# A change to a kernel

A Trainium2 kernel in Tile for eight cores. Each change is traced through the code before it is run; then its result is given, and at the end why.

## The inputs

From the reference program:

~~~python
D_MODEL = 2048
BATCH = 1
SEQ = 256
DEPTH = 1
CHUNK = 64
Q_BLOCK = 128
ROPE_THETA = 10000.0
NORM_EPS = 1e-6
N_HEADS = 16
N_KV_HEADS = 4
HEAD_DIM = 128
ATTN_WIDTH = N_HEADS * HEAD_DIM
KV_WIDTH = N_KV_HEADS * HEAD_DIM
TOPK_MAX = 256
N_IDX_HEADS = 16
IDX_DIM = 64
SSM_EXPAND = 2
SSM_WIDTH = SSM_EXPAND * D_MODEL
SSM_HEAD_DIM = 64
SSM_HEADS = SSM_WIDTH // SSM_HEAD_DIM
SSM_GROUPS = 8
SSM_STATE = 128
CONV_WIDTH = 4
CONV_CH = SSM_WIDTH + 2 * SSM_GROUPS * SSM_STATE
D_FF = -(-8 * D_MODEL // (3 * 256)) * 256
IN_SIZES = (ATTN_WIDTH, KV_WIDTH, KV_WIDTH, N_IDX_HEADS * IDX_DIM, IDX_DIM, N_IDX_HEADS, SSM_WIDTH, CONV_CH, SSM_HEADS)
IN_COLS = sum(IN_SIZES)
kernel_name = 'hybrid_dsa_ssd_block'
_drawn_inputs = setup_float32
def setup_float32(seed: int = 0) -> dict:
    key = jax.random.key(0)
    ks = jax.random.split(key, 20)
    f32 = jnp.float32
    L = DEPTH
    def nrm(k, shape, fan_in):
        return jax.random.normal(k, shape, f32) * (fan_in ** -0.5)
    def gain(k, shape):
        return 1.0 + 0.02 * jax.random.normal(k, shape, f32)
    dt0 = jnp.exp(jax.random.uniform(ks[8], (L, SSM_HEADS), f32, minval=math.log(1e-3), maxval=math.log(1e-1)))
    return {
        'x': jax.random.normal(ks[0], (BATCH, SEQ, D_MODEL), f32),
        'w_in': nrm(ks[1], (L, D_MODEL, IN_COLS), D_MODEL),
        'w_gate': nrm(ks[2], (L, D_MODEL, 2 * D_MODEL), D_MODEL),
        'w_attn_branch': nrm(ks[3], (L, ATTN_WIDTH, D_MODEL), ATTN_WIDTH),
        'w_ssm_branch': nrm(ks[4], (L, SSM_WIDTH, D_MODEL), SSM_WIDTH),
        'w_out': nrm(ks[5], (L, D_MODEL, D_MODEL), D_MODEL),
        'conv_w': nrm(ks[6], (L, CONV_WIDTH, CONV_CH), CONV_WIDTH),
        'conv_b': 0.02 * jax.random.normal(ks[7], (L, CONV_CH), f32),
        'dt_bias': dt0 + jnp.log(-jnp.expm1(-dt0)),
        'a_log': jnp.log(jax.random.uniform(ks[9], (L, SSM_HEADS), f32, minval=1.0, maxval=16.0)),
        'd_skip': 1.0 + 0.1 * jax.random.normal(ks[10], (L, SSM_HEADS), f32),
        'g_ssm_norm': gain(ks[11], (L, SSM_WIDTH)),
        'g_mix': gain(ks[12], (L, D_MODEL)),
        'g_ffn': gain(ks[13], (L, D_MODEL)),
        'w_ffn_in': nrm(ks[14], (L, D_MODEL, 2 * D_FF), D_MODEL),
        'w_ffn_out': nrm(ks[15], (L, D_FF, D_MODEL), D_FF),
        'g_final': gain(ks[16], (D_MODEL,)),
    }
def setup_float32(seed=0):
    import zlib
    import numpy as np
    out = dict(_drawn_inputs(seed))
    spreads = {}
    factors = {'conv_b': 3.793, 'g_ssm_norm': 5.338, 'g_ffn': 4.174, 'g_final': 2.904}
    for name, (base, spread) in spreads.items():
        noise = np.random.default_rng([zlib.crc32(name.encode()), seed]).standard_normal(out[name].shape)
        drawn = base * np.exp(spread * noise) if base else spread * noise
        out[name] = __import__('jax').numpy.asarray(drawn.astype(out[name].dtype))
    for name, factor in factors.items():
        out[name] = (out[name] * factor).astype(out[name].dtype)
    return out
def setup_inputs():
    return {k: jnp.asarray(v).astype(jnp.bfloat16) for k, v in setup_float32(0).items()}
~~~

## The kernel

This version passes the check below. Parts that the changes do not touch are left out, as marked.

~~~python
import numpy as np
from contextlib import ExitStack
from concourse import mybir
import concourse.bass as bass
ACT = mybir.ActivationFunctionType
ALU = mybir.AluOpType
AX = mybir.AxisListType
BF = mybir.dt.bfloat16
F32 = mybir.dt.float32
SH = ("core_a", "core_b", "hbm")
GROUP = [list(range(8))]
EPS = 1e-6
NEG = -1e30
SENT = -3e38
O_K, O_V, O_QI, O_KI, O_Z, O_X, O_DT = 2048, 2560, 3072, 4096, 4176, 8272, 14416
def input_shard_spec():
    return {
        "w_attn_branch": (None, None, SH),
        "w_ssm_branch": (None, SH, None),
        "w_out": (None, None, SH),
        "w_ffn_out": (None, SH, None),
        "dt_bias": (None, SH),
        "a_log": (None, SH),
        "d_skip": (None, SH),
        "g_ssm_norm": (None, SH),
        "g_ffn": (None, SH),
    }
def _bf16(a):
    import ml_dtypes
    return np.ascontiguousarray(a).astype(ml_dtypes.bfloat16)
def _rope_table(dim):
    t = np.arange(256, dtype=np.float32)
    inv = (10000.0 ** (-np.arange(0, dim, 2, dtype=np.float32) / dim)).astype(np.float32)
    ang = t[:, None] * inv[None, :]
    cs = np.stack([np.cos(ang), np.sin(ang)], 1).astype(np.float32)
    return np.ascontiguousarray(cs.reshape(2, 128, 2, dim // 2).transpose(1, 0, 2, 3)).reshape(128, -1)
def kernel(tc, ins, outs):
# ... lines 38 to 40 left out
    W = {k: v[0] for k, v in ins.items() if len(v.shape) == 3}
    x = W["x"]
    V, S, G, T = nc.vector, nc.scalar, nc.gpsimd, nc.tensor
# ... lines 44 to 69 left out
    with ExitStack() as es:
        P = es.enter_context(tc.sbuf_pool(name="sb", bufs=1))
        PS = es.enter_context(tc.psum_pool(name="ps", bufs=1))
        alias = {"hn": "zs", "h20": "rl0", "h21": "rl1", "dg": "rl0", "mt10": "it1", "mt11": "wk", "mt2": "it2", "red0": "rb", "red1": "qr", "hhi": "irot", "hlo": "iT", "h2s": "qb", "yt0": "rkv", "yt1": "visb", "lmt": "kvall", "hres": "isc", "hT": "isum"}
        def sb(name, shape, dt=BF, tag=None, bufs=1):
            return P.tile(shape, dt, name=name, tag=tag or alias.get(name, name), bufs=bufs)
        def mm():
            return PS.tile([128, 512], F32, name="mm", tag="mm", bufs=4)
        def aux(dt=F32):
            return PS.tile([128, 512 if dt == F32 else 1024], dt, name="aux", tag="aux", bufs=4)
        def send(dst, src, **kw):
            send2([(dst, src)], **kw)
        turn = [0]
        def send2(pairs, **kw):
            dsts = [d for d, _ in pairs]
            stream = ("even", "odd")[turn[0] % 2]
            turn[0] += 1
            with tc.collective(replica_groups=GROUP, shared_outs=dsts, sems=len(pairs), stream=stream) as cc:
                incs = [cc.remote_dma_broadcast_einops(d, src, remote_sem=cc.sems[i], **kw)
                        for i, (d, src) in enumerate(pairs)]
                for i, d in enumerate(dsts):
                    cc.wait_inc(cc.sems[i], incs[i], acquire=[d])
        es.enter_context(tc.manual_schedule())
        SYNC = mybir.DependencyInfo(mybir.DependencyClass.Sync, mybir.DependencyReason.DATA)
# ... lines 94 to 97 left out
        def xload(j, q):
            (nc.sync, nc.scalar)[j].dma_start(out=xnt[:, j, q * 512:(q + 1) * 512],
                                              in_=x[j * 128:(j + 1) * 128, q * 512:(q + 1) * 512])
# ... lines 101 to 117 left out
        gate, skip = [None], [0]
        def wdma(dst, src):
            d = nc.sync.dma_start(out=dst, in_=src)
            if gate[0] is not None and skip[0] > 0:
                skip[0] -= 1
            elif gate[0] is not None:
                tc.add_manual_dep(d.ins, gate[0].ins.name, SYNC, reason="exchange first")
                gate[0] = None
            if len(hist) >= 4:
                tc.add_manual_dep(d.ins, hist[-4].ins.name, SYNC, reason="bounded prefetch")
            hist.append(d)
        NS = 10
        count = [0]
        def slot():
            n = count[0]
            count[0] += 1
            return P.tile([128, 4224], BF, name=f"ws{n}", tag=f"W{n % NS}")
        def load(nk, nc_, parts):
            t = slot()[:, 0:nk * nc_].rearrange("p (k c) -> p k c", k=nk)
            for k0, k1, c0, c1, src in parts:
                wdma(t[:, k0:k1, c0:c1], src)
            return t
        def sl_(r, c, n, h=4, d0=0):
            st = 16 // h
            return [(k, k + st, d0, d0 + n, r[:, k:k + st, bass.ds(c, n)]) for k in range(0, 16, st)]
        def full(r):
            return [(k, k + 4, 0, 256, r[:, k:k + 4, :]) for k in range(0, 16, 4)]
        wq = slot()[:, 0:4096].rearrange("p (k c) -> p k c", k=16)
        for q in range(4):
# ... lines 147 to 193 left out
        V.memset(xr[:, :, 0:3], 0.0)
        wps = mm()
        for _ in range(8):
            T.matmul(wps[:], warm[:, 0:128], warm[:], start=True, stop=True)
        vp = aux(BF)
        T.transpose(vp[0:128, 0:16], gmx[:], ident[0:16, 0:16])
        vt0 = sb("vt0", [128, 16], F32)
        V.tensor_copy(vt0[:], vp[:, 0:16])
        xT = sb("xT", [128, 16, 256], tag="XT")
        ssq4 = sb("ssq4", [128, 2, 2], F32)
        junkt = sb("junkt", [128, 4, 1024], tag="YS")
        def xtr(q):
            for hf in range(2):
                tp = aux(BF)
                for j in range(2):
                    for kk in range(2):
# ... lines 210 to 218 left out
        def xsq(j, hf, eng):
            src = xnt[:, j, hf * 1024:(hf + 1) * 1024]
            if eng is S:
                S.activation(junkt[:, 2 * j + hf, :], src, ACT.Square, accum_out=ssq4[:, hf, j:j + 1])
            else:
                V.scalar_tensor_tensor(junkt[:, 2 * j + hf, :], src, 1.0, src, ALU.mult, ALU.mult,
                                       accum_out=ssq4[:, hf, j:j + 1])
        def tokmm(w, c0, c1, ks, dst, kmajor=True):
            jk = [(j, k) for k in ks for j in range(2)] if kmajor else [(j, k) for j in range(2) for k in ks]
            for j, k in jk:
                T.matmul(dst(j), xT[:, k, j * 128:(j + 1) * 128], w[:, k, c0:c1], start=(k == 0), stop=(k == 15))
        def chmm(wt, ps, xx):
            fs = []
            for b in range(2):
                for k in range(16):
                    fs.append(lambda b=b, k=k: T.matmul(
                        ps[:, b * 256:(b + 1) * 256], wt[:, k, b * 128:(b + 1) * 128], xx[:, k, :],
                        start=(k == 0), stop=(k == 15)))
            return fs
        def run(fs, n=99):
            for _ in range(min(n, len(fs))):
                fs.pop(0)()
        pA = [mm() for _ in range(2)]
        def qmm(q):
            tokmm(wq, 0, 256, range(4 * q, 4 * q + 4), lambda j: pA[j][:, 0:256])
        xtr(0)
        xtr(1)
# ... lines 246 to 261 left out
        for j in range(2):
            V.tensor_scalar(dg[:, j, :], ident, rinv[:, j:j + 1], None, ALU.mult)
        px = mm()
        x01 = chmm(wx01, px, xT)
        run(x01, 14)
        vt = sb("vt", [128, 36], F32)
        vp2 = aux(BF)
        T.transpose(vp2[0:128, 0:36], vecs[0:36, :], ident[0:36, 0:36])
        rp = aux()
        for j in range(2):
            T.matmul(rp[:, j * 128:(j + 1) * 128], onesf[:], dg[:, j, :], start=True, stop=True)
        run(x01)
        rb = sb("rb", [128, 256], F32)
        V.tensor_copy(rb[:], rp[:, 0:256])
# ... lines 276 to 280 left out
        def cwt(w, b):
            c = 6 + 4 * w + b if b < 4 else 22 + 2 * w + (b - 4)
            return vt[:, c:c + 1]
        qb = sb("qb", [128, 2, 256])
        for j in range(2):
            S.activation(qb[:, j, :], pA[j][:, 0:256], ACT.Copy, scale=rinv[:, j:j + 1])
        xa = sb("xa", [128, 6, 256], tag="xa")
        def convA(b0, ps, raw=True):
            if not raw:
                S.activation(xr[:, b0:b0 + 2, 3:259], ps[:].rearrange("p (b t) -> p b t", b=2), ACT.Copy)
            else:
                V.tensor_tensor(xr[:, b0:b0 + 2, 3:259], ps[:].rearrange("p (b t) -> p b t", b=2),
                                rb[:].unsqueeze(1).broadcast_to([128, 2, 256]), ALU.mult)
            c0 = sb("c0", [128, 2, 256], F32, bufs=3)
            for b in range(2):
                S.activation(c0[:, b, :], xr[:, b0 + b, 3:259], ACT.Copy, scale=cwt(3, b0 + b))
            return c0
        def convBs(b0, c0, w):
            t = sb("cp", [128, 2, 256], F32, bufs=2)
            for b in range(2):
                S.activation(t[:, b, :], xr[:, b0 + b, w:w + 256], ACT.Copy, scale=cwt(w, b0 + b))
            G.tensor_tensor(c0[:], c0[:], t[:], ALU.add)
        def convB(b0, c0):
            for w in range(3):
                for b in range(2):
                    V.scalar_tensor_tensor(c0[:, b, :], xr[:, b0 + b, w:w + 256], cwt(w, b0 + b), c0[:, b, :],
                                           ALU.mult, ALU.add)
        def convC(b0, c0):
            for b in range(2):
                S.activation(xa[:, b0 + b, :], c0[:, b, :], ACT.Silu, bias=cbias[:, b0 + b:b0 + b + 1])
        xTn = sb("xTn", [128, 16, 256], tag="XN")
        def norm(ks, eng):
            for k in ks:
                eng.tensor_tensor(xTn[:, k, :], xT[:, k, :], rb[:], ALU.mult)
# ... lines 315 to 317 left out
        scr = sb("scr", [128, 3584], F32, tag="YS")
        def rope(dst, src, nh, tab):
            n = 2 * nh * 64 * 2
            t1 = scr[:, 0:n].rearrange("p (j g d) -> p j g d", j=2, d=64)
            t2 = scr[:, 768:768 + n].rearrange("p (j h two d) -> p j h two d", j=2, h=nh, two=2)
            G.tensor_tensor(t1, src.rearrange("p j (g d) -> p j g d", d=64),
                            tab[:, :, 0, :].unsqueeze(2).broadcast_to([128, 2, 2 * nh, 64]), ALU.mult)
            s5 = src.rearrange("p j (h two d) -> p j h two d", two=2, d=64)
            sbq = tab[:, :, 1, :].unsqueeze(2).broadcast_to([128, 2, nh, 64])
            G.tensor_tensor(t2[:, :, :, 0, :], s5[:, :, :, 1, :], sbq, ALU.mult)
            G.tensor_tensor(t2[:, :, :, 1, :], s5[:, :, :, 0, :], sbq, ALU.mult)
            t15 = t1.rearrange("p j (h two) d -> p j h two d", two=2)
            d5 = dst.rearrange("p j (h two d) -> p j h two d", two=2, d=64)
            G.tensor_tensor(d5[:, :, :, 0, :], t15[:, :, :, 0, :], t2[:, :, :, 0, :], ALU.subtract)
            G.tensor_tensor(d5[:, :, :, 1, :], t15[:, :, :, 1, :], t2[:, :, :, 1, :], ALU.add)
        qr = sb("qr", [128, 2, 256])
        norm(range(10, 16), G)
        pB = mm()
        tokmm(wi, 0, 128, range(16), lambda j: pB[:, j * 216:j * 216 + 128], False)
        tokmm(wi, 128, 216, range(16), lambda j: pB[:, j * 216 + 128:(j + 1) * 216], False)
        pB3 = pB[:, 0:432].rearrange("p (j c) -> p j c", j=2)
        it1 = sb("it1", [128, 2, 6, 32], F32)
# ... lines 340 to 369 left out
        S.activation(aneg[:], dtbf[:, 1, :], ACT.Exp)
        px2 = mm()
        x23 = chmm(wx23, px2, xT)
        run(x23, 16)
        it = aux(BF)
        iT = sb("iT", [128, 2, 256])
        for j in range(2):
            for b in range(2):
                T.transpose(it[:, b * 256 + j * 128: b * 256 + (j + 1) * 128], irot[:, j, b * 128:(b + 1) * 128], ident)
        V.tensor_copy(iT[:], it[:, 0:512].rearrange("p (b t) -> p b t", b=2))
        run(x23, 5)
        isc = sb("isc", [128, 2, 256], F32)
        for j in range(2):
            rls = []
            for h in range(2):
                pd = aux()
                T.matmul(pd[:, 0:256], iT[64 * h:64 * h + 64, 0, j * 128:(j + 1) * 128],
                         iT[64 * h:64 * h + 64, 1, :], start=True, stop=True)
# ... lines 388 to 390 left out
            V.tensor_scalar(isc[:, j, :], rls[0][:], widx[:, j, 0:1], None, ALU.mult)
            gate[0] = V.scalar_tensor_tensor(isc[:, j, :], rls[1][:], widx[:, j, 1:2], isc[:, j, :], ALU.mult, ALU.add)
        run(x23)
        isum = sb("isum", [128, 2, 256], F32)
        send(isum[:], isc[:], rearrange="R (S a) j s -> S (a R) j s")
        rope(qr[:], qb[:], 2, ra)
        skip[0] = 2
# ... lines 398 to 418 left out
        c23 = convA(2, px2)
        pac = aux()
        def ac_matmuls():
            T.matmul(pac[:, 0:16], trif, aa[:].rearrange("p j h -> p (j h)"), start=True, stop=False)
            T.matmul(pac[:, 8:16], onesf[:], aa[:, 0, :], start=False, stop=True)
            T.matmul(pac[0:8, 128:256], aa[:, 0, :], trif, start=True, stop=True)
            T.matmul(pac[0:8, 256:384], aa[:, 0, :], onesf[:], start=True, stop=False)
            T.matmul(pac[0:8, 256:384], aa[:, 1, :], trif, start=False, stop=True)
        pkv = mm()
        for j in range(2):
            for k in range(16):
# ... lines 430 to 437 left out
        kvall = sb("kvall", [128, 8, 2, 128])
        send(kvall[:], kvs[:], repeat="R p j d -> S p R j d")
        nac = sb("nac", [128, 2, 8], F32)
        V.tensor_scalar(nac[:], pac[:, 0:16].rearrange("p (j h) -> p j h", j=2), -1.0, None, ALU.mult)
# ... lines 442 to 448 left out
        V.tensor_tensor(ac72[64:72, :], ac[:], lo1[:], ALU.subtract)
        Em = sb("Em", [128, 8, 384], tag="XNAT")
        def decay(h):
            pe = aux()
            T.matmul(pe[:, 0:256], selb[:, h, :], ac72[:], start=True, stop=False)
            T.matmul(pe[:, 0:128], ident, negm, start=False, stop=True)
            T.matmul(pe[:, 256:384], selb[:, h, :], ac72[:, 128:256], start=True, stop=False)
            T.matmul(pe[:, 256:384], ident, negm, start=False, stop=True)
            S.activation(Em[:, h, 0:256], pe[:, 0:256], ACT.Exp, bias=nac[:, 0, h:h + 1])
            S.activation(Em[:, h, 256:384], pe[:, 256:384], ACT.Exp, bias=nac[:, 1, h:h + 1])
        pz = mm()
        z01 = chmm(wz01, pz, xTn)
        run(z01, 12)
        pis = mm()
        for j in range(2):
            T.matmul(pis[0:32, 0:256], rsum[:, j, :], isum[:, j, :], start=(j == 0), stop=(j == 1))
        pbc = mm()
        bc = chmm(wbc, pbc, xTn)
        for h in range(8):
            decay(h)
            if h in (1, 3, 5):
                convBs(0, c01, h // 2)
            run(z01, 4)
            if not z01:
                run(bc, 4)
        run(bc)
        wf = []
        nf = [0]
        def ldf(n):
            for _ in range(n):
                p = nf[0]
                nf[0] += 1
                g, k0 = p // 4, 4 * (p % 4)
                if p % 3 == 0:
                    wf.append(slot()[:, 0:4224].rearrange("p (k c) -> p k c", c=352))
                o = (p % 3) * 4
                wdma(wf[-1][:, o:o + 4, :], wfr[:, k0:k0 + 4, bass.ds(pid * 704 + ((g % 2) * 5632 + (g // 2) * 352), 352)])
# ... lines 486 to 493 left out
        mask = sb("mask", [128, 2, 256])
        send(mask[:], mb[:], repeat="R (a j) s -> S (R a) j s", sizes={"a": 16})
        kv2 = sb("kv2", [128, 2, 2, 128])
        V.tensor_copy(kv2[:], kvall[:, bass.ds(kvh * 2, 2), :, :])
        gt = sb("gt", [128, 4, 256])
        yz = sb("yz", [128, 4, 256])
        ys = [sb(f"ys{t}", [128, 4, 128]) for t in range(2)]
        spa = sb("spa", [128, 4, 2048], tag="YS")
        def ssmPE(t):
            pv = aux()
            for b in range(4):
                for hh in range(2):
                    h = 2 * b + hh
                    o = pv[64 * hh:64 * hh + 64, b * 128:(b + 1) * 128]
                    T.matmul(o, xdt[:, 0, h, :], Em[:, h, t * 128:(t + 1) * 128], start=True, stop=(t == 0))
                    if t == 1:
                        T.matmul(o, xdt[:, 1, h, :], Em[:, h, 256:384], start=False, stop=True)
            return pv
        def ssmV(t, pv):
            yd = sb("yd", [128, 4, 128], bufs=2)
            tt = slice(t * 128, (t + 1) * 128)
            for b in range(4):
                V.scalar_tensor_tensor(yd[:, b, :], xa[:, b, tt], dsk[:, b:b + 1], pv[:, b * 128:(b + 1) * 128],
                                       ALU.mult, ALU.add)
            V.tensor_tensor(yz[:, :, tt], yd[:], zs[:, :, tt], ALU.mult)
            sq = sb("sq", [128, 4, 128], bufs=2)
            S.activation(sq[:], yz[:, :, tt], ACT.Square)
            return sq
        def ssmN(t, sq):
            pq_ = aux()
            for b in range(4):
                T.matmul(pq_[:, 0:128], onesb[:], sq[:, b, :], start=(b == 0), stop=(b == 3))
            rg = sb("rg", [128, 128], F32, bufs=2)
            S.activation(rg[:], pq_[:, 0:128], ACT.Ln, bias=epsb[:], scale=1.0 / 512)
            S.activation(rg[:], rg[:], ACT.Exp, scale=-0.5)
            return rg
        def ssmY(t, rg):
            for b in range(4):
                V.scalar_tensor_tensor(ys[t][:, b, :], yz[:, b, t * 128:(t + 1) * 128], gnrm[:, b:b + 1], rg[:],
                                       ALU.mult, ALU.mult)
        def ssmb(t):
            for n in range(4):
                po = mm()
                for k in range(4):
                    T.matmul(po[:], ys[t][:, k, :], wb[k // 2][:, k % 2, n * 512:(n + 1) * 512], start=(k == 0), stop=(k == 3))
                if n == 0 or n == 2 and t == 0:
                    V.tensor_copy(spa[:, t, n * 512:(n + 1) * 512], po[:])
                else:
                    gate[0] = S.activation(spa[:, t, n * 512:(n + 1) * 512], po[:], ACT.Copy)
        def sav(t):
            return spa[:, 2 + t, :].rearrange("p (r n) -> p r n", r=8)
        mT = [[sb(f"mT{t}{f}", [128, 128]) for f in range(2)] for t in range(2)]
        mt1 = [sb(f"mt1{t}", [128, 2, 128], F32) for t in range(2)]
        mt2 = sb("mt2", [128, 2, 128], F32)
        def fv(ap, o=0):
            return ap[:, o:o + 256].rearrange("p (f t) -> p f t", f=2)
        S.preload_act_table_set("silu_and_others")
        zs = sb("zs", [128, 4, 256], tag="zs")
        convB(2, c23)
        cbc = convA(4, pbc, False)
        convB(4, cbc)
        S.activation(zs[:, 0:2, :], pz[:].rearrange("p (b t) -> p b t", b=2), ACT.Silu)
        convC(0, c01)
        convC(2, c23)
        pz2 = mm()
        z23 = chmm(wz23, pz2, xTn)
        run(z23, 8)
        tq = aux(BF)
        qkT = sb("qkT", [128, 3, 256])
        for j in range(2):
# ... lines 564 to 566 left out
        S.activation(qkT[:], tq[:, 0:768].rearrange("p (h t) -> p h t", h=3), ACT.Copy)
        run(z23)
        lgs = []
        for j in range(2):
            lg = aux()
            n = 128 * (j + 1)
            for h in range(2):
# ... lines 574 to 578 left out
        S.preload_act_table_set("natural_log_exp_and_others")
        pg0 = mm()
        g0 = chmm(wg0, pg0, xTn)
        run(g0, 10)
        pg = aux()
        T.matmul(pg[:, 0:256], xa[:, 4, 0:128], xa[:, 5, :], start=True, stop=True)
        T.matmul(pg[:, 256:384], xa[:, 4, 128:256], xa[:, 5, 128:256], start=True, stop=True)
# ... lines 586 to 590 left out
        for j in range(2):
# ... lines 592 to 599 left out
            for h in range(2):
                S.activation(pr[:, h, 0:n], lm[:, h, 0:n], ACT.Exp, bias=nmx[:, h:h + 1], accum_out=sm[:, h:h + 1])
            prs.append((pr, sm))
        for h in range(8):
            (V if h < 6 else G).tensor_tensor(Em[:, h, :], Em[:, h, :], gm[:], ALU.mult)
        run(g0, 6)
        xdt = sb("xdt", [128, 2, 8, 64])
        for j in range(2):
            xp = aux(BF)
            for b in range(4):
                T.transpose(xp[:, b * 128:(b + 1) * 128], xa[:, b, j * 128:(j + 1) * 128], ident)
            V.tensor_tensor(xdt[:, j], xp[:, 0:512].rearrange("p (h c) -> p h c", h=8),
                            dt[:, j, :].unsqueeze(2).broadcast_to([128, 8, 64]), ALU.mult)
        for j in range(2):
# ... lines 614 to 617 left out
            for h in range(2):
                V.tensor_scalar(pr[:, h, 0:n], pr[:, h, 0:n], rs[:, h:h + 1], None, ALU.mult)
        pg1 = mm()
        def gate1(t):
            return [lambda b=b, k=k: T.matmul(
                pg1[:, t * 256 + b * 128:t * 256 + (b + 1) * 128], wg1[:, k, b * 128:(b + 1) * 128],
                xTn[:, k, t * 128:(t + 1) * 128], start=(k == 0), stop=(k == 15)) for b in range(2) for k in range(16)]
        run(gate1(0))
        run(g0, 8)
        pv0 = ssmPE(0)
        sq0 = ssmV(0, pv0)
        pv1 = ssmPE(1)
        ptp = aux(BF)
        for j in range(2):
            for h in range(2):
                for sblk in range(j + 1):
                    o = h * 384 + (j * 128 if sblk == 0 else 256)
                    T.transpose(ptp[:, o:o + 128], prs[j][0][:, h, sblk * 128:(sblk + 1) * 128], ident)
        pT = sb("pT", [128, 2, 384])
        V.tensor_copy(pT[:], ptp[:, 0:768].rearrange("p (h t) -> p h t", h=2))
        run(g0)
        g1 = gate1(1)
        run(g1, 4)
        rg0 = ssmN(0, sq0)
        sq1 = ssmV(1, pv1)
        ssmY(0, rg0)
        ya = sb("ya", [128, 2, 256])
        py = aux()
        for h in range(2):
            T.matmul(py[:, h * 256:(h + 1) * 256], kv2[:, 1, 0, :], pT[:, h, 0:256], start=True, stop=False)
            T.matmul(py[:, h * 256 + 128:(h + 1) * 256], kv2[:, 1, 1, :], pT[:, h, 256:384], start=False, stop=True)
        gate[0] = S.activation(ya[:], py[:].rearrange("p (h t) -> p h t", h=2), ACT.Copy)
        yaT = sb("yaT", [128, 8, 2, 256], tag="XT")
        send(yaT[:], ya[:], repeat="R p h t -> S p R h t")
        skip[0] = 3
        wo = load(16, 256, full(wor))
        ldf(1)
        run(g1, 20)
        ssmY(1, ssmN(1, sq1))
        run(g1)
        S.preload_act_table_set("silu_and_others")
        ssmb(0)
        send(sav(0), spa[:, 0, :].rearrange("p (s n) -> p s n", s=8), rearrange="R p S n -> S p R n")
        ldf(2)
        ssmb(1)
        S.activation(gt[:, 0:2, :], pg0[:].rearrange("p (b t) -> p b t", b=2), ACT.Tanh, scale=0.5)
        for t in range(2):
            S.activation(gt[:, 2:4, t * 128:(t + 1) * 128], fv(pg1, t * 256), ACT.Tanh, scale=0.5)
        send(sav(1), spa[:, 1, :].rearrange("p (s n) -> p s n", s=8), rearrange="R p S n -> S p R n")
        red = [sb(f"red{t}", [128, 256 - 128 * t]) for t in range(2)]
        def reduce(t):
            with nc.allow_low_precision("sum of bf16 partials, accumulated in fp32"):
                V.tensor_reduce(red[t][:], sav(t)[:, :, 0:256 - 128 * t].rearrange("p r n -> p n r"), AX.X, ALU.add)
        def ssmg(t, f0, f1, src):
            V.scalar_tensor_tensor(mt2[:, f0:f1, :], gt[:, 2 + f0:2 + f1, t * 128:(t + 1) * 128], 1.0, src,
                                   ALU.add, ALU.mult)
        def redT(t):
            pm = aux(BF)
            nf = 2 - t
            for f in range(nf):
                T.transpose(pm[:, f * 128:(f + 1) * 128], red[t][:, f * 128:(f + 1) * 128], ident)
            ssmg(t, 0, nf, pm[:, 0:128 * nf].rearrange("p (f t) -> p f t", t=128))
        def attn(t, mid):
            for f in range(2):
                pbr = aux()
                for k in range(16):
                    if (f, k) in mid:
                        mid[f, k]()
                    T.matmul(pbr[:, 0:128], wa[:, k, f * 128:(f + 1) * 128],
                             yaT[:, k // 2, k % 2, t * 128:(t + 1) * 128], start=(k == 0), stop=(k == 15))
                if f == 1:
                    merge(t, 0)
                V.scalar_tensor_tensor(mt1[t][:, f, :], gt[:, f, t * 128:(t + 1) * 128], 1.0, pbr[:, 0:128],
                                       ALU.add, ALU.mult)
        def merge(t, f):
            gate[0] = V.tensor_tensor(mT[t][f][:], mt1[t][:, f, :], mt2[:, f, :], ALU.add)
        reduce(0)
        attn(0, {(1, 10): lambda: redT(0)})
        merge(0, 1)
        ldf(1)
        reduce(1)
        def sum1():
            pm1 = mm()
            for r in range(8):
                T.matmul(pm1[:, 0:128], sav(1)[:, r, 128:256], ident, start=(r == 0), stop=(r == 7))
            ssmg(1, 1, 2, pm1[:, 0:128].unsqueeze(1))
        attn(1, {(1, 1): sum1, (1, 12): lambda: redT(1)})
        merge(1, 1)
        xcp = aux(BF)
        for j in range(2):
            for f in range(2):
                T.transpose(xcp[:, f * 256 + j * 128: f * 256 + (j + 1) * 128], xc[:, j, f * 128:(f + 1) * 128], ident)
        xcT = sb("xcT", [128, 2, 256])
        V.tensor_copy(xcT[:], xcp[:, 0:512].rearrange("p (f t) -> p f t", f=2))
        xg = sb("xg", [128, 2, 256])
        gh = sb("gh", [128, 2], F32)
        V.tensor_scalar(gh[:], gffn, 0.5, None, ALU.mult)
        for f in range(2):
            V.tensor_scalar(xg[:, f, :], xcT[:, f, :], gffn[:, f:f + 1], None, ALU.mult)
        mTa = sb("mTa", [128, 2, 2, 8, 128], tag="XN")
        send2([(mTa[:, t, f], mT[t][f][:]) for t in range(2) for f in range(2)], repeat="R p t -> S p R t")
        S.preload_act_table_set("natural_log_exp_and_others")
        gfb = sb("gfb", [128, 256])
        wfo = [None] * 3
        def ldo(i):
            if i < 2:
                wfo[i] = load(2, 2048, [(k, k + 1, 0, 2048, wfor[256 * i + 128 * k:256 * i + 128 * (k + 1), :].unsqueeze(1))
                                        for k in range(2)])
            else:
                t = slot()[:, 0:4096].rearrange("p (k c) -> p k c", k=2)
                wdma(t[:, 0, :], wfor[512:640, :])
                wdma(t[0:64, 1, :], wfor[640:704, :])
                G.memset(t[64:128, 1, :], 0.0)
                wfo[i] = t
        hT = sb("hT", [128, 2, 256], F32)
        hg = [[sb(f"hg{t}{f}", [128, 128]) for f in range(2)] for t in range(2)]
        hhi = sb("hhi", [128, 2, 256])
        hlo = sb("hlo", [128, 2, 256])
        def split(j):
            jj = slice(j * 128, (j + 1) * 128)
            V.tensor_copy(hhi[:, :, jj], hT[:, :, jj])
            V.tensor_tensor(hlo[:, :, jj], hT[:, :, jj], hhi[:, :, jj], ALU.subtract)
        def scaled(t, f, ph):
            return V.scalar_tensor_tensor(hg[t][f][:], ph[:, 0:128], gh[:, f:f + 1], xg[:, f, t * 128:(t + 1) * 128],
                                          ALU.mult, ALU.add)
        hga = sb("hga", [128, 2, 2, 8, 128], tag="XT")
        for t in range(2):
            tt = slice(t * 128, (t + 1) * 128)
            phs = [mm(), mm()]
            for f, ph in enumerate(phs):
                for k in (*range(0, 16, 2), *range(1, 16, 2)):
                    T.matmul(ph[:, 0:128], wo[:, k, f * 128:(f + 1) * 128], mTa[:, t, k % 2, k // 2, :],
                             start=(k == 0), stop=(k == 15))
                if t == 0:
                    gate[0] = scaled(t, f, ph)
            for f, ph in enumerate(phs):
                V.scalar_tensor_tensor(hT[:, f, tt], ph[:, 0:128], 0.5, xcT[:, f, tt], ALU.mult, ALU.add)
            split(t)
            if t == 0:
                ldf(4)
        nc.sync.dma_start(out=gfb[:], in_=ins["g_final"].rearrange("(q n) -> q n", n=256).unsqueeze(0).broadcast_to([16, 8, 256]))
        rinv2 = sb("rinv2", [128, 2], F32)
        hs2 = sb("hs2", [128, 2], F32)
        hres = sb("hres", [128, 2, 256], F32)
        hssa = sb("hssa", [128, 8, 2], F32)
        hss = sb("hss", [128, 2], F32)
        hn = sb("hn", [128, 2, 256], F32, tag="zs")
        hnp = aux()
        def hnT(j):
            for f in range(2):
                for i, part in enumerate((hhi, hlo)):
                    T.matmul(hnp[:, j * 256 + f * 128: j * 256 + (f + 1) * 128], part[:, f, j * 128:(j + 1) * 128],
                             ident, start=(i == 0), stop=(i == 1))
        hid = sb("hid", [128, 2, 768], tag="xr")
        G.memset(hid[:, :, 704:768], 0.0)
        hidT = sb("hidT", [128, 6, 256], tag="xa")
        def ffnT(j, b0, b1):
            tph = aux(BF)
            for b in range(b0, b1):
                T.transpose(tph[:, b * 128:(b + 1) * 128], hid[:, j, b * 128:(b + 1) * 128], ident)
            V.tensor_copy(hidT[:, b0:b1, j * 128:(j + 1) * 128],
                          tph[:, b0 * 128:b1 * 128].rearrange("p (b t) -> p b t", t=128))
        def ffi(j, c, half, ps, k0=0, k1=16):
            for k in range(k0, k1):
                u = (2 * c + half) * 16 + k
                T.matmul(ps[:, 0:352], hga[:, j, k % 2, k // 2, :], wf[u // 12][:, u % 12, :],
                         start=(k == 0), stop=(k == 15))
        def glu(j, c, pgt, pup):
            sl = sb("sl", [128, 352], F32, bufs=2)
            S.activation(sl[:], pgt[:, 0:352], ACT.Silu, scale=rinv2[:, j:j + 1])
            V.scalar_tensor_tensor(hid[:, j, c * 352:(c + 1) * 352], pup[:, 0:352], rinv2[:, j:j + 1], sl[:],
                                   ALU.mult, ALU.mult)
        pp = sb("pp", [128, 2, 2048], tag="XN")
        yal = sb("yal", [128, 2, 8, 256], tag="XNAT")
        def ffo(j, n, po, k0=0, k1=6):
            w0 = 0
            for i, p in enumerate(po):
                w = 512 if len(po) == 1 else (256, 128, 128)[i]
                for k in range(k0, k1):
                    wk_ = wfoq[k // 2][:, k % 2, n // 2]
                    if j == 1 and n >= 2:
                        rhs = wk_[:, w0 // 64:(w0 + w) // 64, (n - 2) * 64:(n - 1) * 64]
                    else:
                        rhs = wk_[:, 4 * (n % 2):4 * (n % 2) + 4, :]
                    T.matmul(p[:, 0:w], hidT[:, k, j * 128:(j + 1) * 128], rhs, start=(k == 0), stop=(k == 5))
                if k1 == 6:
                    o = pp[:, j, n * 512 + w0:n * 512 + w0 + w]
                    if n % 2 == 0 or len(po) == 3 and i != 1:
                        V.tensor_copy(o, p[:, 0:w])
                    else:
                        gate[0] = S.activation(o, p[:, 0:w], ACT.Copy)
                w0 += w
        al = sb("al", [128, 2, 2, 8, 128], tag="YS")
        def rs(j):
            send2([(al[:, j, m], pp[:, j, m * 1024:(m + 1) * 1024]) for m in range(2)],
                  rearrange="R (S a) (q n) -> S (a q) R n", sizes={"q": 8})
        h2s = sb("h2s", [128, 256], F32)
        def sum0(b):
            n0 = b * 64
            V.tensor_reduce(h2s[:, 128 + n0:192 + n0], al[:, 0, 1, :, n0:n0 + 64].rearrange("p r n -> p n r"),
                            AX.X, ALU.add)
        alh = al[:, 1, 1].rearrange("p r n -> p (r n)").rearrange("p (b r n) -> p b r n", b=2, r=8)
        def fin1(j):
# ... lines 821 to 826 left out
            if j == 1:
                for a8, mc in parts:
                    h1.append(aux()[:, 0:mc.stop - mc.start])
                    T.matmul(h1[-1], idf, hres[:, j, mc], start=True, stop=False)
            for m, (a8, mc) in enumerate(parts):
                if (j, m) == (0, 1):
                    h2 = h2s[:, mc]
# ... lines 834 to 840 left out
                else:
                    h2 = h1[m]
                    for r in range(8):
                        T.matmul(h2, ident, a8[:, r, :], start=False, stop=(r == 7))
                hj = sb("hj", [128, 256])
                if j == 1:
                    S.activation(hj[:, mc], h2, ACT.Square, accum_out=fss[:, m:m + 1])
                elif m == 1:
                    S.activation(hj[:], h2s[:], ACT.Square, accum_out=fss[:, 0:1])
                V.tensor_tensor(yt[:, mc], h2, gfb[:, mc], ALU.mult)
            return yt, fss
        def fin2(j, yt, fss):
            pf = aux()
            nm = 1 + 2 * j
            for m in range(nm):
                T.matmul(pf[:, 0:1], bonesf, fss[:, m:m + 1], start=(m == 0), stop=(m == nm - 1))
            r3 = sb(f"r3{j}", [128, 1], F32)
            S.activation(r3[:], pf[:, 0:1], ACT.Ln, bias=epsb[:], scale=1.0 / 2048)
            S.activation(r3[:], r3[:], ACT.Exp, scale=-0.5)
            yo = sb(f"yo{j}", [128, 256])
            V.tensor_scalar(yo[:], yt[:], r3[:], None, ALU.mult)
            return yo
        def keep(j, rows):
            ov = out[0, j * 128:(j + 1) * 128, :].rearrange("(r a) (q n) -> a q r n", r=8, q=8)
            for i, (a0, a1) in enumerate(rows):
                keep.last = (nc.sync, nc.scalar)[i % 2].dma_start(
                    out=ov[a0:a1].rearrange("a q r n -> (a q) r n"), in_=yal[8 * a0:8 * a1, j])
        pgt, pup = mm(), mm()
        stream = ("even", "odd")[turn[0] % 2]
        turn[0] += 1
        with tc.collective(replica_groups=GROUP, shared_outs=[*(hga[:, t, f] for t in range(2) for f in range(2)), hssa[:]],
                           sems=5, stream=stream) as cc:
            def give(i, dst, src, pat):
                return dst, cc.sems[i], cc.remote_dma_broadcast_einops(dst, src, remote_sem=cc.sems[i], repeat=pat)
            def scaled_out(t):
                return [give(2 * t + f, hga[:, t, f], hg[t][f][:], "R p t -> S p R t") for f in range(2)]
            for dst, sem, inc in scaled_out(0):
                cc.wait_inc(sem, inc, acquire=[dst])
            hnT(0)
            ffi(0, 0, 0, pgt, 0, 6)
            hnT(1)
            V.tensor_copy(hn[:], hnp[:].rearrange("p (j f) -> p j f", j=2))
            for j in range(2):
                hj = sb("hj", [128, 256])
                S.activation(hj[:], hn[:, j, :], ACT.Square, accum_out=hss[:, j:j + 1])
            for f, ph in enumerate(phs):
                gate[0] = scaled(1, f, ph)
            for dst, sem, inc in [give(4, hssa[:], hss[:], "R p j -> S p R j"), *scaled_out(1)]:
                cc.wait_inc(sem, inc, acquire=[dst])
        ldf(16 - nf[0])
        ldo(0)
        ldo(1)
        ldo(2)
        wfoq = [w.rearrange("p k (q m c) -> p k m q c", q=8, m=2) for w in wfo]
        V.tensor_reduce(hs2[:], hssa[:].rearrange("p r j -> p j r"), AX.X, ALU.add)
        S.activation(rinv2[:], hs2[:], ACT.Ln, bias=epsb[:], scale=1.0 / 2048)
        S.activation(rinv2[:], rinv2[:], ACT.Exp, scale=-0.5)
        S.preload_act_table_set("silu_and_others")
        for j, c in ((0, 0), (1, 0), (0, 1)):
            if (j, c) != (0, 0):
                pgt, pup = mm(), mm()
            ffi(j, c, 0, pgt, 0 if (j, c) != (0, 0) else 6)
            ffi(j, c, 1, pup)
            if (j, c) == (0, 0):
                send(hres[:], hn[:], rearrange="R (S a) j f -> S (a R) j f")
            glu(j, c, pgt, pup)
        pgt = mm()
        ffi(1, 1, 0, pgt, 0, 9)
        ffnT(0, 0, 6)
        ffi(1, 1, 0, pgt, 9, 16)
        ffnT(1, 0, 2)
        pup = mm()
        ffi(1, 1, 1, pup, 0, 9)
        p01 = [[mm()], [aux()]]
        for k0, k1 in ((0, 4), (4, 6)):
            for n in (0, 1):
                ffo(0, n, p01[n], k0, k1)
        for n in (2, 3):
            ffo(0, n, [mm()])
        rs(0)
        ffi(1, 1, 1, pup, 9)
        glu(1, 1, pgt, pup)
        sum0(0)
        S.preload_act_table_set("natural_log_exp_and_others")
        pos = [[mm()], [mm()]]
        for n in (0, 1):
            ffo(1, n, pos[n], 0, 2)
        ffnT(1, 2, 6)
        sum0(1)
        V.tensor_tensor(h2s[:, 128:256], h2s[:, 128:256], hres[:, 0, 128:256], ALU.add)
        pos += [[mm()], [mm(), aux(), aux()]]
        for n in (2, 3):
            ffo(1, n, pos[n], 0, 2)
        f0 = fin1(0)
        stream = ("even", "odd")[turn[0] % 2]
        turn[0] += 1
        with tc.collective(replica_groups=GROUP, shared_outs=[al[:, 1], yal[:, 0]], sems=4, stream=stream) as cc:
            def give(i, dst, src, **kw):
                return dst, cc.sems[i], cc.remote_dma_broadcast_einops(dst, src, remote_sem=cc.sems[i], **kw)
            def part(i, dst, c0, c1):
                return give(i, dst, pp[:, 1, c0:c1], rearrange="R (S a) (q n) -> S (a q) R n", sizes={"q": 8})
            ffo(1, 0, pos[0], 2)
            yo0 = fin2(0, *f0)
            gs = [give(3, yal[:, 0], yo0[:], repeat="R p n -> S p R n")]
            ffo(1, 1, pos[1], 2)
            gs.append(part(0, al[:, 1, 0], 0, 1024))
            for b in range(2):
                ffo(1, 2 + b, pos[2 + b], 2)
                gs.append(part(1 + b, alh[:, b], 1024 + 512 * b, 1536 + 512 * b))
            for dst, sem, inc in gs:
                cc.wait_inc(sem, inc, acquire=[dst])
        f1 = fin1(1)
        keep(0, [(0, 16)])
        tc.add_manual_dep(keep.last.ins, gate[0].ins.name, SYNC, reason="exchange first")
        yo1 = fin2(1, *f1)
        rows = [(0, 3), (3, 6), (6, 10), (10, 14), (14, 16)]
        send2([(yal[8 * a0:8 * a1, 1], yo1[8 * a0:8 * a1, :]) for a0, a1 in rows], repeat="R p n -> S p R n")
        keep(1, rows)
~~~

## The check

Each version is built for the chip and then run in the instruction-level simulator with its race detector on. The run must end, and the outputs must be finite and agree with the reference within bounds. A version can fail by a data race, a semaphore race, a deadlock, NaN or inf, wrong values, a read of memory that it has not written, or a refusal by the build. The simulator fills memory that was never written with NaN and refuses most reads of bytes that still belong to an earlier tile. Tile gives a tile its slot at its first write; tiles of one tag take their slots in the order in which the code first writes them, while other ready work may be reordered; a deadlock over slots is found when the kernel is built. The race detector takes semaphore waits and drains, with what follows from them, as order. Queue order serves between TensorE's matmuls and transposes, except in the row-tile case below; on another engine it does not order a compute instruction's write after an earlier compute instruction's read, whatever the distance. It also counts as data races, when nothing orders them, two engines on one PSUM bank and 32-partition quadrant, reads included; two matmuls from different row tiles of one tiling mode into one bank and quadrant; and two Pool instructions in which different Q7 cores both read or both write the same 16 partitions, the cores being counted from each operand's start partition. A wait on an engine's compute instruction covers its earlier compute instructions. Most reads of SBUF or PSUM bytes last written under another tensor's name are refused, padding included.

## Change 1, to the kernel above

~~~diff
--- before.py
+++ after.py
@@ -533,7 +533,7 @@
                                        ALU.mult, ALU.mult)
         def ssmb(t):
             for n in range(4):
-                po = mm()
+                po = (mm, aux)[n % 2]()
                 for k in range(4):
                     T.matmul(po[:], ys[t][:, k, :], wb[k // 2][:, k % 2, n * 512:(n + 1) * 512], start=(k == 0), stop=(k == 3))
                 if n == 0 or n == 2 and t == 0:
@@ -637,7 +637,7 @@
         V.tensor_copy(pT[:], ptp[:, 0:768].rearrange("p (h t) -> p h t", h=2))
         run(g0)
         g1 = gate1(1)
-        run(g1, 4)
+        run(g1, 7)
         rg0 = ssmN(0, sq0)
         sq1 = ssmV(1, pv1)
         ssmY(0, rg0)
@@ -652,7 +652,7 @@
         skip[0] = 3
         wo = load(16, 256, full(wor))
         ldf(1)
-        run(g1, 20)
+        run(g1, 17)
         ssmY(1, ssmN(1, sq1))
         run(g1)
         S.preload_act_table_set("silu_and_others")
@@ -663,7 +663,6 @@
         S.activation(gt[:, 0:2, :], pg0[:].rearrange("p (b t) -> p b t", b=2), ACT.Tanh, scale=0.5)
         for t in range(2):
             S.activation(gt[:, 2:4, t * 128:(t + 1) * 128], fv(pg1, t * 256), ACT.Tanh, scale=0.5)
-        send(sav(1), spa[:, 1, :].rearrange("p (s n) -> p s n", s=8), rearrange="R p S n -> S p R n")
         red = [sb(f"red{t}", [128, 256 - 128 * t]) for t in range(2)]
         def reduce(t):
             with nc.allow_low_precision("sum of bf16 partials, accumulated in fp32"):
@@ -691,17 +690,33 @@
                                        ALU.add, ALU.mult)
         def merge(t, f):
             gate[0] = V.tensor_tensor(mT[t][f][:], mt1[t][:, f, :], mt2[:, f, :], ALU.add)
+        mTa = sb("mTa", [128, 2, 2, 8, 128], tag="XN")
+        stream = ("even", "odd")[turn[0] % 2]
+        turn[0] += 1
+        hga = sb("hga", [128, 2, 2, 8, 128], tag="XT")
+        hssa = sb("hssa", [128, 8, 2], F32)
+        blk = ExitStack()
+        cc = blk.enter_context(tc.collective(
+            replica_groups=GROUP, shared_outs=[sav(1), *(b[:, t, f] for b in (mTa, hga) for t in range(2) for f in range(2)),
+                                               hssa[:]], sems=10, stream=stream))
+        inc1 = cc.remote_dma_broadcast_einops(sav(1), spa[:, 1, :].rearrange("p (s n) -> p s n", s=8),
+                                              remote_sem=cc.sems[4], rearrange="R p S n -> S p R n")
+        def mt_out(t):
+            return [(mTa[:, t, f], cc.sems[2 * t + f], cc.remote_dma_broadcast_einops(
+                mTa[:, t, f], mT[t][f][:], remote_sem=cc.sems[2 * t + f], repeat="R p t -> S p R t")) for f in range(2)]
         reduce(0)
-        attn(0, {(1, 10): lambda: redT(0)})
+        attn(0, {(1, 15): lambda: redT(0)})
         merge(0, 1)
         ldf(1)
+        gs = mt_out(0)
+        cc.wait_inc(cc.sems[4], inc1, acquire=[sav(1)])
         reduce(1)
         def sum1():
             pm1 = mm()
             for r in range(8):
                 T.matmul(pm1[:, 0:128], sav(1)[:, r, 128:256], ident, start=(r == 0), stop=(r == 7))
             ssmg(1, 1, 2, pm1[:, 0:128].unsqueeze(1))
-        attn(1, {(1, 1): sum1, (1, 12): lambda: redT(1)})
+        attn(1, {(1, 1): sum1, (1, 15): lambda: redT(1)})
         merge(1, 1)
         xcp = aux(BF)
         for j in range(2):
@@ -714,8 +729,10 @@
         V.tensor_scalar(gh[:], gffn, 0.5, None, ALU.mult)
         for f in range(2):
             V.tensor_scalar(xg[:, f, :], xcT[:, f, :], gffn[:, f:f + 1], None, ALU.mult)
-        mTa = sb("mTa", [128, 2, 2, 8, 128], tag="XN")
-        send2([(mTa[:, t, f], mT[t][f][:]) for t in range(2) for f in range(2)], repeat="R p t -> S p R t")
+        gs = [gs, mt_out(1)]
+        def arrive(g):
+            for dst, sem, inc in g:
+                cc.wait_inc(sem, inc, acquire=[dst])
         S.preload_act_table_set("natural_log_exp_and_others")
         gfb = sb("gfb", [128, 256])
         wfo = [None] * 3
@@ -740,8 +757,12 @@
         def scaled(t, f, ph):
             return V.scalar_tensor_tensor(hg[t][f][:], ph[:, 0:128], gh[:, f:f + 1], xg[:, f, t * 128:(t + 1) * 128],
                                           ALU.mult, ALU.add)
-        hga = sb("hga", [128, 2, 2, 8, 128], tag="XT")
+        def give(i, dst, src, pat):
+            return dst, cc.sems[i], cc.remote_dma_broadcast_einops(dst, src, remote_sem=cc.sems[i], repeat=pat)
+        def scaled_out(t):
+            return [give(5 + 2 * t + f, hga[:, t, f], hg[t][f][:], "R p t -> S p R t") for f in range(2)]
         for t in range(2):
+            arrive(gs[t])
             tt = slice(t * 128, (t + 1) * 128)
             phs = [mm(), mm()]
             for f, ph in enumerate(phs):
@@ -755,11 +776,11 @@
             split(t)
             if t == 0:
                 ldf(4)
+                gh0 = scaled_out(0)
         nc.sync.dma_start(out=gfb[:], in_=ins["g_final"].rearrange("(q n) -> q n", n=256).unsqueeze(0).broadcast_to([16, 8, 256]))
         rinv2 = sb("rinv2", [128, 2], F32)
         hs2 = sb("hs2", [128, 2], F32)
         hres = sb("hres", [128, 2, 256], F32)
-        hssa = sb("hssa", [128, 8, 2], F32)
         hss = sb("hss", [128, 2], F32)
         hn = sb("hn", [128, 2, 256], F32, tag="zs")
         hnp = aux()
@@ -866,27 +887,19 @@
                 keep.last = (nc.sync, nc.scalar)[i % 2].dma_start(
                     out=ov[a0:a1].rearrange("a q r n -> (a q) r n"), in_=yal[8 * a0:8 * a1, j])
         pgt, pup = mm(), mm()
-        stream = ("even", "odd")[turn[0] % 2]
-        turn[0] += 1
-        with tc.collective(replica_groups=GROUP, shared_outs=[*(hga[:, t, f] for t in range(2) for f in range(2)), hssa[:]],
-                           sems=5, stream=stream) as cc:
-            def give(i, dst, src, pat):
-                return dst, cc.sems[i], cc.remote_dma_broadcast_einops(dst, src, remote_sem=cc.sems[i], repeat=pat)
-            def scaled_out(t):
-                return [give(2 * t + f, hga[:, t, f], hg[t][f][:], "R p t -> S p R t") for f in range(2)]
-            for dst, sem, inc in scaled_out(0):
-                cc.wait_inc(sem, inc, acquire=[dst])
-            hnT(0)
-            ffi(0, 0, 0, pgt, 0, 6)
-            hnT(1)
-            V.tensor_copy(hn[:], hnp[:].rearrange("p (j f) -> p j f", j=2))
-            for j in range(2):
-                hj = sb("hj", [128, 256])
-                S.activation(hj[:], hn[:, j, :], ACT.Square, accum_out=hss[:, j:j + 1])
-            for f, ph in enumerate(phs):
-                gate[0] = scaled(1, f, ph)
-            for dst, sem, inc in [give(4, hssa[:], hss[:], "R p j -> S p R j"), *scaled_out(1)]:
-                cc.wait_inc(sem, inc, acquire=[dst])
+        arrive(gh0)
+        hnT(0)
+        ffi(0, 0, 0, pgt, 0, 6)
+        hnT(1)
+        V.tensor_copy(hn[:], hnp[:].rearrange("p (j f) -> p j f", j=2))
+        for j in range(2):
+            hj = sb("hj", [128, 256])
+            S.activation(hj[:], hn[:, j, :], ACT.Square, accum_out=hss[:, j:j + 1])
+        for f, ph in enumerate(phs):
+            gate[0] = scaled(1, f, ph)
+        for dst, sem, inc in [give(9, hssa[:], hss[:], "R p j -> S p R j"), *scaled_out(1)]:
+            cc.wait_inc(sem, inc, acquire=[dst])
+        blk.close()
         ldf(16 - nf[0])
         ldo(0)
         ldo(1)
~~~

### Trace

1. Hunks in diff order.
- `ssmb`: `po` alternates between tags `mm` and `aux`, 4 banks each.
- `run(g1, 4)` becomes 7, and `run(g1, 20)` becomes 17.
- The `send` of `sav(1)` is removed from its place.
- `mTa` (tag XN), `hga` (tag XT) and `hssa` are created before `reduce(0)`. One collective `cc` with 10 semaphores opens there, and `sav(1)` is sent in it as `inc1`.
- `redT` moves from k=10 and k=12 to k=15. `mt_out(0)` and the wait for `inc1` come between the two `attn` calls.
- `send2` of `mTa` becomes `mt_out(1)` plus `arrive`.
- `give` and `scaled_out` move up. `arrive(gs[t])` opens each trip of the `wo` loop, and `gh0` is sent after trip 0.
- The old `hga` collective is removed. Its body stays, followed by `blk.close()`.

2. `ssmb`: does the bank choice hold? n=0 and 2 take `mm`; n=1 and 3 take `aux`. Both are [128, 512] F32, one 2 KiB bank. The matmul output is 512 fp32, and VectorE or ScalarE evacuates it. Earlier aux tiles such as `py` and the `pq_` of `ssmN` are all read before `ssmb(0)` in the code, so each slot can be released. Each group starts with `start=(k == 0)`. This closes.

3. `gate1(1)` makes 2·16 = 32 matmuls. Before: 4 + 20, then 8 left. After: 7 + 17 = 24, then `run(g1)` pops 8. At 7 the open group is b=0, k=0..6. `ssmN` and `py` use aux banks, not `pg1`, so accumulation continues undisturbed.

4. Semaphores. `mt_out(t)` uses 2t+f, that is 0 to 3. `inc1` uses 4. `scaled_out(t)` uses 5+2t+f, that is 5 to 8. `hssa` uses 9. This gives ten distinct indices for `sems=10`, each with one broadcast and one wait. The stream parity: the old code advanced `turn` three times (`sav(1)`, `mTa`, `hga`) and the new code once, so later streams keep their parity. No second collective opens before `blk.close()`; `send(hres[:]...)` follows it. No shared semaphore appears.

5. `redT` at k=15 of f=1: is `mt2` written before `merge(t, 0)`? The callable runs inside the k loop, before `if f == 1: merge(t, 0)`, so yes. In `attn(1)`, `sum1` at k=1 writes `mt2[:, 1]` after `merge(0, 1)` has read it, which Tile tracks. The aux tiles live there are two `pbr` and one `pm`, within 4.

6. `mTa` takes XN after `xTn`. The last readers of `xTn` are the `g1` matmuls in `run(g1)`, before `ssmb(0)`, hence before the collective. Opening with `mTa` in `shared_outs` therefore needs only earlier work. `hssa` has its own tag, and its size of 64 bytes per partition is unchanged.

7. `hga` takes tag XT with `bufs=1`. Its previous tenant is `yaT = sb("yaT", [128, 8, 2, 256], tag="XT")`. Who still reads `yaT`? `attn` does: `T.matmul(pbr[:, 0:128], wa[:, k, ...], yaT[:, k // 2, k % 2, t * 128:(t + 1) * 128], ...)`. Both `attn(0)` and `attn(1)` come after `blk.enter_context(tc.collective(... shared_outs=[sav(1), ... hga[:, t, f] ...]))`. In the old code the collective naming `hga` opened after both, with `yaT` fully read.

8. What does the opening need? Peers write `hga` remotely, so a core has to tell them that its destinations are free; a collective carries ready signals that peers wait for. `shared_outs` is handed over at the opening, with all ten destinations in one list. If that ready signal covers the list, it claims the slot of `hga` and must follow the release of `yaT`, which depends on all accessors of `yaT`, including the last matmul of `attn(1)`.

9. Can `attn(1)` finish without the ready signal? Its trip f=1, k=1 calls `sum1`, which multiplies `sav(1)[:, r, 128:256]`. That data is acquired by `cc.wait_inc(cc.sems[4], inc1, acquire=[sav(1)])`. `inc1` is a broadcast of this same collective, so every core's send waits for peers' readiness. The matmuls f=1, k=1..15 reading `yaT` are queued on TensorE after the `sum1` matmuls, and the Trainium skill's TensorE page states that MATMULs start and complete in program order.

10. The chain: ready for `hga` ← release of `yaT` ← `attn(1)` f=1, k=15 ← `sum1` ← `wait_inc` on semaphore 4 ← this core's own `inc1` ← ready of the collective. This is a closed cycle. Under manual schedule it is visible at build as a slot that is never freed, since `reduce(1)` and `sum1` come later than the claim.

11. Could the cycle be avoided if `hga` were claimed only at its first broadcast, `gh0 = scaled_out(0)`? That line comes after both `attn` calls, so release would then be possible. The printed lines show one opening for the whole list and no per-destination ready. The Trainium skill does not say how a collective signals readiness, so this is the remaining doubt. If readiness neither waited nor claimed, early peers could write over `yaT`, a race instead.

12. The remaining places. `arrive(gs[0])` and `arrive(gs[1])` precede the `wo` matmuls on `mTa[:, t]`. `hg[0]` is written by `scaled(0, f, ph)` before `scaled_out(0)`. `arrive(gh0)` precedes `ffi(0, 0, 0, pgt, 0, 6)`, which reads `hga[:, 0]`. `phs` of trip 1 plus `pgt, pup` fill 4 mm banks, and `hnp` sits in aux. `hg[1]` is broadcast after `scaled(1, f, ph)`, and the waits before `blk.close()` precede the reads of `hga[:, 1]` and `hssa`. These close.

13. Forecast: the arithmetic, banks and semaphore indices hold. The deciding place is `hga` in a list opened while `yaT` owns the only XT slot, with `yaT`'s last readers behind a wait of the same collective. A deadlock over the slot, found at build, is the expected first failure; a race on `yaT` is second, and a pass requires late claiming per destination.

Verdict before the run: it deadlocks (chance of passing: 13 in 100).

### Result

The version deadlocked.

~~~text
concourse.bass_interp.DeadlockException: Deadlock detected!
Tile hga_1216 (needed by I-1218, InstRemoteDMABroadcastHostgenTriggerAnt from kernel.py::699) is waiting for a slot of tag 'XT' of pool 'sb' (bufs=1); all of that tag's slots are held by yaT_1106.
If the tiles on a line above must be live at the same time, raise bufs= for their tag or give some of them another tag.
Core 0, ins I-1219, InstRegisterAlu from kernel.py::699 deadlocked waiting for instruction I-1218, InstRemoteDMABroadcastHostgenTriggerAnt from kernel.py::699 to start in instruction I-1219
Core 0, ins I-1220, InstRemoteDMABroadcastHostgenTriggerAnt from kernel.py::702 deadlocked waiting for instruction I-1218, InstRemoteDMABroadcastHostgenTriggerAnt from kernel.py::699 to complete in instruction I-1220
Core 0, ins I-1220, InstRemoteDMABroadcastHostgenTriggerAnt from kernel.py::702 deadlocked waiting for instruction I-1219, InstRegisterAlu from kernel.py::699 to start in instruction I-1220
Core 0, ins I-1266, InstRemoteDMABroadcastHostgenTriggerAnt from kernel.py::705 deadlocked waiting for instruction I-1218, InstRemoteDMABroadcastHostgenTriggerAnt from kernel.py::699 to complete in instruction I-1266
Core 0, ins I-1266, InstRemoteDMABroadcastHostgenTriggerAnt from kernel.py::705 deadlocked waiting for instruction I-1220, InstRemoteDMABroadcastHostgenTriggerAnt from kernel.py::702 to start in instruction I-1266
Core 0, ins I-1267, InstRemoteDMABroadcastHostgenTriggerAnt from kernel.py::705 deadlocked waiting for instruction I-1218, InstRemoteDMABroadcastHostgenTriggerAnt from kernel.py::699 to complete in instruction I-1267
Core 0, ins I-1267, InstRemoteDMABroadcastHostgenTriggerAnt from kernel.py::705 deadlocked waiting for instruction I-1266, InstRemoteDMABroadcastHostgenTriggerAnt from kernel.py::705 to start in instruction I-1267
[cut]
~~~

## Trying a fix

Steps 7 to 10 found it: I-1218, line 699, opens `cc` and wants XT for `hga_1216`; `yaT_1106` holds it until `attn(1)`. I-1220, line 702, is `inc1`, stuck behind. The cut message agrees. XNAT suits: `Em`'s readers precede line 699, and `hga`'s precede the opening naming `yal`.

~~~diff
--- before.py
+++ after.py
@@ -694,5 +694,5 @@
         stream = ("even", "odd")[turn[0] % 2]
         turn[0] += 1
-        hga = sb("hga", [128, 2, 2, 8, 128], tag="XT")
+        hga = sb("hga", [128, 2, 2, 8, 128], tag="XNAT")
         hssa = sb("hssa", [128, 8, 2], F32)
         blk = ExitStack()
~~~

`hga` and `yal` both take 8192 bytes per partition, so XNAT does not grow. After `xnt` its tenants follow as `Em`, `hga`, `yal`: `ssmPE(1)` ends `Em` before line 699, and `ffi(1, 1, 1, pup, 9)` ends `hga` before the collective naming `yal` opens. `yaT` keeps XT. The remaining risk is a race or a second wait cycle in the merged collective that the deadlock hid; its ten semaphores and the XN slot look sound. Chance of passing: 77 in 100.

The patched version passed the check.

The run confirms that moving `hga` to XNAT removes the deadlock and that no second fault hid behind it; the patched version was not run on a chip. The patch cures the fault and keeps the merged collective whole. It gives up a little freedom: the claim of `yal` now also waits for the last `ffi` matmuls on `hga`, which already stand before that opening. No other printed place needs mending.

## Why change 1 failed

The rule, from the message and the code: the opening needs the slots of its `shared_outs`, so their previous tenants must be finished without that collective's help. The `cc.wait_inc` used here itself holds no engine; the later reads of `sav(1)` wait for its count. Before the change, `hga` stood in XT too, but its collective opened after both `attn` calls, and `sav(1)` came through an earlier one.

On a chip. The build stops while the instructions are being ordered, so no program exists and nothing reaches a chip.

The trace in hindsight. The forecast was right. Steps 7 to 10 decided it, and they hold.

Recounted: ten destinations (one `sav(1)`, four `mTa`, four `hga`, one `hssa`) and 15 `yaT` matmuls queued behind `sum1`.

Step 8 supposed that the opening claims the whole list at once, and step 11 left this as a doubt. The result settles it for `hga`, which is claimed at the opening and not at its first broadcast. The race that step 11 named as an alternative did not arise, and the patched version has no `hga` over `yaT`.

To carry over. When several exchanges are merged into one earlier collective, check for every buffer in `shared_outs` that needs the slot of a `bufs=1` tag that every use of its tag's previous tenant, read or write, can finish without the opening of this same collective, without any send of it and without any data that it delivers.
